# A change to a kernel

A Trainium2 kernel in raw Bass. Each change is traced through the code before it is run; then its result is given, and at the end why.

## The inputs

From the reference program:

~~~python
D_MODEL = 1024
BATCH = 1
SEQ = 256
DEPTH = 2
MIX_WIDTH = D_MODEL
HEAD_DIM = 64
ATTN_WIDTH = D_MODEL // 2
N_Q_HEADS = ATTN_WIDTH // HEAD_DIM
N_KV_HEADS = N_Q_HEADS // 4
KV_WIDTH = N_KV_HEADS * HEAD_DIM
WINDOW = 128
BLOCK = 128
ROPE_THETA = 500000.0
ROPE_DIM = HEAD_DIM // 4
CONV_WIDTH = D_MODEL // 4
CONV_K = 3
POOL_WIDTH = D_MODEL // 4
POOL_WINDOWS = (2, 4, 8, 16)
POOL_GROUP = POOL_WIDTH // len(POOL_WINDOWS)
IN_WIDTH = ATTN_WIDTH + 2 * KV_WIDTH + 3 * CONV_WIDTH + POOL_WIDTH
IN_SPLITS = (ATTN_WIDTH,
             ATTN_WIDTH + KV_WIDTH,
             ATTN_WIDTH + 2 * KV_WIDTH,
             ATTN_WIDTH + 2 * KV_WIDTH + CONV_WIDTH,
             ATTN_WIDTH + 2 * KV_WIDTH + 2 * CONV_WIDTH,
             ATTN_WIDTH + 2 * KV_WIDTH + 3 * CONV_WIDTH)
PEER_HEADS = 8
PEER_NKEYS = 128
PEER_EXPERTS = PEER_NKEYS * PEER_NKEYS
PEER_QDIM = 256
PEER_TOPK = 16
PEER_CHUNK = 128
EPS = 1e-6
MASK_VALUE = -1e30
DEPTH_2 = 1
MIX_WIDTH_2 = D_MODEL
def setup_inputs(seed=0):
    out = dict(first_inputs(seed))
    for name, value in second_inputs(seed + 1).items():
        if name != "x":
            out[name + "_2"] = value
    return out
def setup_inputs(seed=0):
    import zlib
    import numpy as np
    out = dict(_drawn_inputs(seed))
    spreads = {}
    factors = {'norm1_g': 3.465,
     'norm2_g': 3.67,
     'q_norm_g': 8.0,
     'k_norm_g': 8.0,
     'attn_sink': 8.0,
     'mix_norm_w_2': 2.824,
     's5_lambda_re_2': 64.0,
     's5_lambda_im_2': 37.752,
     's5_log_dt_2': 38.032,
     's5_b_re_2': 52.384,
     's5_b_im_2': 52.056,
     's5_c_re_2': 54.224,
     's5_c_im_2': 52.008,
     'ssd_conv_b_2': 6.32,
     'ssd_d_2': 168.807,
     'ssd_norm_w_2': 4.289,
     'xa_norm_w_2': 8.0,
     'mem_norm_w_2': 8.0,
     'ffn_norm_w_2': 4.759,
     'ffn_conv_b_2': 33.946,
     'final_norm_w_2': 21.977}
    for name, (base, spread) in spreads.items():
        noise = np.random.default_rng([zlib.crc32(name.encode()), seed]).standard_normal(out[name].shape)
        drawn = base * np.exp(spread * noise) if base else spread * noise
        out[name] = __import__('jax').numpy.asarray(drawn.astype(out[name].dtype))
    for name, factor in factors.items():
        out[name] = (out[name] * factor).astype(out[name].dtype)
    return out
~~~

## The kernel

This version passes the check below. Parts that the changes do not touch are left out, as marked.

~~~python
import math
from contextlib import ExitStack
import concourse.bass as bass
from concourse import mybir
ALU = mybir.AluOpType
ACT = mybir.ActivationFunctionType
F32 = mybir.dt.float32
F32R = mybir.dt.float32r
I32 = mybir.dt.int32
U32 = mybir.dt.uint32
AX_X = mybir.AxisListType.X
P = 128
T = 256
TT = T // P
D = 1024
KD = D // P
DEPTH = 2
# ... lines 18 to 20 left out
HIGHS = 4
# ... lines 22 to 31 left out
V_OUT = 22
V_XQ, V_XK, V_XV, V_XO = 30, 38, 46, 54
V_FFN, N_FF = 62, 22
# ... lines 35 to 46 left out
W_MIX, W_XA, W_MEM, W_FFN, W_FIN = (_cols(8) for _ in range(5))
# ... lines 48 to 51 left out
W_COLS = _at
_at = 0
C_ID, C_ONE, C_BLK, C_ROT, C_TRI, C_CAUS = (_cols(128) for _ in range(6))
C_IOTA, C_I16, C_INV = _cols(128), _cols(16), _cols(1)
C_COLS = _at
C_MASK, C_CNT = 0, 512
IN_ORDER = (4, 0, 1, 2, 3, 5, 12, 13, 6, 7, 10, 11, 8, 9)
HOISTED = 8
# ... lines 60 to 65 stand in the diff
    if i < 4 * AHEAD - 2:
        return 4 * ((i - 2 * AHEAD) // 2) + 4 + i % 2
    return i
def layer_stream(layer):
    first = layer * PER_LAYER
    units, place = [], {}
    for name, u, n in (("in", U_IN, N_IN), ("out", U_OUT, N_OUT), ("wq", U_WQ, N_WQ)):
        place[name] = len(units)
        units += [first + u + i for i in (IN_ORDER if name == "in" else range(n))]
    place["exp"] = len(units)
    units += [first + U_EXP + expert_unit(i) for i in range(N_EXP)]
    return units, place
def hoisted_units(layer):
    own = [(layer * PER_LAYER + U_ADB + i, 16 + i) for i in range(N_ADB - HOISTED, N_ADB)]
    after = (layer + 1) * PER_LAYER
# ... lines 81 to 85 left out
STREAM = [u for units, _ in PLACES for u in units] + [BASE2 + V_IN + i for i in V_ORDER] + list(range(BASE2 + V_OUT, UNITS))
STARTS = [sum(len(units) for units, _ in PLACES[:n]) for n in range(DEPTH + 1)]
I_IN, I_OUT, I_XQ, I_XK, I_XV, I_XO, I_FFN, I_END = (STARTS[DEPTH] + u for u in (V_IN, V_OUT, V_XQ, V_XK, V_XV, V_XO, V_FFN, UNITS2))
# ... lines 89 to 91 left out
    def mark(self, ins, name):
        self.n[name] = self.n.get(name, 0) + 1
        ins.then_inc(self.sems(name), 1)
# ... lines 95 to 97 left out
    def wait(self, name, value):
        self.eng.wait_ge(self.sems(name), value)
def program(nc, wstream, consts, mixconst, crow, xT, memT, pos, vec2, s5b, s5c, wglu, wdt, out):
    ctx = ExitStack()
    with ctx:
# ... lines 103 to 116 left out
        HF, HR = two("normed", [P, KD, 2 * T])
        sb("pad_work", [P, 16])
        H, H_LO, H_HI = HF[:, :, T:2 * T], HR[:, :, T:2 * T], HR[:, :, 0:T]
        WK, WK_LO = two("work", [P, 2, D])
        HOT = nc.alloc_sbuf_tensor_at("one_hots", [P, HIGHS, D], F32, offset=-(-nc.sbuf_base // 32) * 32)
        RING_HI = sb("ring_hi", [P, HIGHS, D], F32R)
        H32 = WK[:, :, :].rearrange("p a (k t) -> p (a k) t", t=T)
        X = sb("residual", [P, KD, T])
        CST = sb("consts_sb", [P, C_COLS])
        PK = sb("pool_and_keys", [P, 512])
        S1G = sb("scale_gain", [P, 16])
        RS = sb("rstd", [P, 3, T])
        RT = sb("token_rstd", [P, 4])
# ... lines 130 to 132 left out
        PS = ctx.enter_context(nc.psum_tensor("banks", [P, 8, 512], F32))
# ... lines 134 to 137 left out
        units_used = ctx.enter_context(nc.semaphore("units_used"))
# ... lines 139 to 141 left out
        def S(name):
            if name not in named:
                named[name] = pools[0][len(named)]
            return named[name]
# ... lines 146 to 151 left out
        def col(t, c):
            return t[:, c:c + 1]
        ident = CST[:, C_ID:C_ID + P]
        ones = CST[:, C_ONE:C_ONE + P]
# ... lines 156 to 162 left out
        class Arena:
# ... lines 164 to 181 left out
            def split(self, *shape):
# ... lines 183 to 192 left out
        def used(u):
            return u + 1
        class Tiles:
# ... lines 196 to 204 left out
            def linear(self, pe, u0, n, hi, lo, s0, behind=None):
                for i in range(n):
                    if behind and i >= 4:
                        pe.wait_ge(S("x_mixed"), i - 3)
# ... lines 209 to 212 left out
                    pe.wait_ge(S("split"), s0 + i + 1)
# ... lines 214 to 251 left out
        def split_high(act, u, fresh):
            arrived(act.eng, u)
            if not fresh:
                act.eng.wait_ge(units_used, u - HIGHS + 1)
            act.mark(act.eng.activation(RING_HI[:, u % HIGHS, :], RING[:, u % SLOTS, :], ACT.Copy), "high")
        def split_low(v, u, n):
            v.wait("high", n + 1)
            v.mark(v.eng.tensor_tensor(RING_LO[:, u % SLOTS, :], RING[:, u % SLOTS, :],
                                       RING_HI[:, u % HIGHS, :].bitcast(F32), ALU.subtract), "split")
        def operand_high(act, hi, full, n, ready, name):
            for k in range(n):
                act.wait(ready, k + 1)
                act.mark(act.eng.activation(hi[:, k, :], full[:, k, :], ACT.Copy), name)
        def operand_low(v, lo, full, hi, n, name, done):
            for k in range(n):
                v.wait(name, k + 1)
                v.mark(v.eng.tensor_tensor(lo[:, k, :], full[:, k, :], hi[:, k, :].bitcast(F32), ALU.subtract), done)
# ... lines 269 to 274 left out
        def norm_squares(act, src, sq, name):
            act(nc.scalar.activation(sq, src, ACT.Square), name + "_squares")
        def norm_sum(pe, sq, n, name, bank=1):
            pe.wait_ge(S(name + "_squares"), 1)
            for k in range(n):
                mm = pe.matmul(PS[:, bank, 0:T], ones, sq[:, k, :], start=(k == 0), stop=(k == n - 1))
            mm.then_inc(S(name + "_sum"), 1)
        def norm_inverse(v, width, name, bank=1):
            v.wait(name + "_sum", 1)
            v(nc.vector.tensor_scalar(RS[:, 0, :], PS[:, bank, 0:T], 1.0 / width, EPS, ALU.mult, ALU.add),
              name + "_var")
            v(nc.vector.reciprocal(RS[:, 1, :], RS[:, 0, :]), name + "_inverse")
        def norm_root(act, name):
            act.wait(name + "_inverse", 1)
            act(nc.scalar.activation(RS[:, 2, :], RS[:, 1, :], ACT.Sqrt), name + "_rstd")
        def norm_apply(v, dst, src, gain, shift, name):
            v.wait(name + "_rstd", 1)
            v(nc.vector.tensor_tensor(dst, src, RS[:, 2:3, :].to_broadcast([P, KD, T]), ALU.mult),
              name + "_scaled")
            for k in range(KD):
                if shift is None:
                    i = nc.vector.tensor_scalar(dst[:, k, :], dst[:, k, :], col(gain, k), None, ALU.mult)
                else:
                    i = nc.vector.tensor_scalar(dst[:, k, :], dst[:, k, :], col(gain, k), col(shift, k),
# ... lines 299 to 311 stand in the diff
        def token_root(act):
            act.wait("x_sum", 1)
            act.mark(nc.scalar.activation(RT[:, 0:2], PS[:, 1, 0:2], ACT.Sqrt, bias=EPS_COL, scale=1.0 / D), "x_std")
        def token_inverse(v):
            v.wait("x_std", 1)
            v.mark(nc.vector.reciprocal(RT[:, 2:4], RT[:, 0:2]), "x_rstd")
        def keep_busy(pe, n):
            for _ in range(n):
# ... lines 320 to 331 stand in the diff
        def flow_low(v, dst, shift, k):
            v.wait("h_high", k + 1)
            if shift is None:
                i = nc.vector.tensor_tensor(H_LO[:, k, :], dst[:, k, :], H_HI[:, k, :].bitcast(F32), ALU.subtract)
            else:
                i = nc.vector.scalar_tensor_tensor(H_LO[:, k, :], dst[:, k, :], col(shift, k),
                                                   H_HI[:, k, :].bitcast(F32), ALU.add, ALU.subtract)
            v.mark(i, "h_low")
        def norm_flow(v, dst, gain, shift):
            flow_scaled(v, dst, gain, 0)
            flow_scaled(v, dst, gain, 1)
            for k in range(KD):
                flow_low(v, dst, shift, k)
                if k + 2 < KD:
                    flow_scaled(v, dst, gain, k + 2)
        def high_flow(act, src, shift):
            for k in range(KD):
                act.wait("h_scaled", k + 1)
                if shift is None:
                    i = nc.scalar.activation(H_HI[:, k, :], src[:, k, :], ACT.Copy)
# ... lines 352 to 360 stand in the diff
                    pe.matmul(dst, w_hi[:, o], H_HI[:, k, :], start=(first and k == 0), stop=False, skip_group_check=True)
                    pe.matmul(dst, w_hi[:, o], H_LO[:, k, :], start=False, stop=False, skip_group_check=True)
                    mm = pe.matmul(dst, w_lo[:, o], H_HI[:, k, :], start=False, stop=(k == KD - 1),
                                   skip_group_check=True)
                    if k == KD - 1:
                        mm.then_inc(units_used, 1)
# ... lines 367 to 383 left out
        with nc.Block() as block:
            @block.sync
            def _(sp):
# ... lines 387 to 396 left out
                sp.dma_start(X[:, :, :], xT).then_inc(S("x_loaded"), 16)
# ... lines 398 to 432 left out
            def _(dve):
# ... lines 434 to 456 left out
                LV = LVS[:, 0, :]
# ... lines 458 to 460 left out
                v.wait("rstd_spread", 1)
                v.wait("split", PRE)
        end_of_block()
        a = Arena()
        V2 = a(W_COLS)
# ... lines 466 to 479 left out
        for layer in range(DEPTH):
            S_IN, S_OUT, S_WQ, S_EXP = (STARTS[layer] + PLACES[layer][1][n] for n in ("in", "out", "wq", "exp"))
            S_END = S_EXP + N_EXP
            LV = LVS[:, layer, :]
# ... lines 484 to 491 left out
            QS, QI, KEY_ROWS = a(20), a(20), a(2, P)
            SC = a(16, T)
            MX, NMX, ESK, SUM = a(16), a(16), a(16), a(16)
# ... lines 495 to 505 left out
            with nc.Block() as block:
# ... lines 507 to 526 left out
                def _(pool):
                    pool.memset(VP, 0.0).then_inc(S("cleared"), 1)
                    pool.memset(CU, 0.0).then_inc(S("cleared"), 1)
                    pool.memset(PU, 0.0).then_inc(S("cleared"), 1)
                @block.tensor
                def _(pe):
                    def unit(i):
                        if i >= 3:
                            pe.wait_ge(S("z_copied"), i - 2)
                        pe.wait_ge(S("split"), i - PRE + 1)
                        unit_product(pe, PS[:, 2 + i % 3, 0:T], S_IN + i, H_HI, H_LO).then_inc(units_used, 1)
# ... lines 538 to 653 left out
                    for k, ready, n in ((6, "pool_low", 1), (7, "pool_low", 2), (0, "mix_low", 1), (1, "mix_low", 2),
                                        (2, "mix_low", 3), (4, "conv_low", 1), (5, "conv_low", 2), (3, "mix_low", 4)):
                        o = slice(k * P, (k + 1) * P)
                        pe.wait_ge(S(ready), n)
                        for i in range(PRE):
                            if k == 6:
# ... lines 660 to 663 left out
                                pe.wait_ge(S("split"), N_IN + i - PRE + 1)
# ... lines 665 to 672 left out
                    for i in range(PRE, N_OUT):
                        pe.wait_ge(S("x_mixed"), i - PRE + 1)
                        pe.wait_ge(S("split"), N_IN + i - PRE + 1)
# ... lines 676 to 681 left out
                def _(sc):
# ... lines 683 to 686 left out
                    def drain(i):
                        sc.wait_ge(units_used, used(S_IN + i))
                        src = PS[:, 2 + i % 3, 0:T]
                        if i < VALUES:
                            gain = L_KG if i == 0 else L_QG
# ... lines 692 to 700 left out
                    def exponentials(j):
# ... lines 702 to 704 left out
                        for i in range(4 * j, 4 * j + 4):
                            act.mark(sc.activation(SC[:, i, :], SC[:, i, :], ACT.Exp, bias=NMX[:, i:i + 1],
                                                   scale=QI[:, i:i + 1], accum_out=SUM[:, i:i + 1]), "exps")
# ... lines 708 to 715 left out
                    act.wait("cleared", 3)
# ... lines 717 to 764 left out
                    for i in range(2):
                        act.mark(sc.activation(MIX_HI[:, 6 + i, :], PS[:, 5, i * T:(i + 1) * T], ACT.Copy,
                                               scale=LV[:, L_PSC + i:L_PSC + i + 1]), "pool_high")
# ... lines 768 to 779 left out
                def _(dve):
# ... lines 781 to 866 left out
                    v.wait("cleared", 3)
# ... lines 868 to 889 left out
                        v(dve.tensor_scalar(CY[:, i, :], CU[:, i, 0:T], w[0], None, ALU.mult), "conv")
# ... lines 891 to 896 left out
                    dve.wait_ge(units_used, used(S_IN + CONV_B))
# ... lines 898 to 903 left out
                    dve.wait_ge(units_used, used(S_IN + CONV_B + 1))
# ... lines 905 to 916 left out
                    for i in range(N_OUT):
                        dve.wait_ge(units_used, used(S_OUT + i))
# ... lines 919 to 929 left out
                    v.wait("x_mixed", N_OUT)
                    v.wait("rstd_spread", 1)
# ... lines 932 to 968 left out
            with nc.Block() as block:
# ... lines 970 to 989 left out
                def _(pe):
                    tiles = Tiles()
                    tiles.n = PRE
                    def keys(h):
                        pe.wait_ge(S("q_copied"), 2 * h + 2)
                        if h >= 2:
                            pe.wait_ge(S("keys_copied"), h - 1)
                        for m in range(4):
                            tt, half = m // 2, m % 2
# ... lines 999 to 1003 left out
                    for h in range(1, 8):
                        for i in range(PRE if h == 1 else 2 * h, 2 * h + 2):
                            b = tiles.bank_after(pe, "q_copied")
                            pe.wait_ge(S("split"), i - PRE + 1)
                            unit_product(pe, PS[:, b, 0:T], S_WQ + i, H_HI, H_LO).then_inc(units_used, 1)
# ... lines 1009 to 1011 left out
                    def ahead():
                        for p in range(AHEAD):
                            if p >= 2:
                                pe.wait_ge(S("ahead_gelu"), p - 1)
                            for e in range(2):
# ... lines 1017 to 1021 left out
                                if u >= E0:
                                    pe.wait_ge(S("split"), S0 + u - E0 + 1)
# ... lines 1024 to 1047 left out
                    for g in range(GROUPS):
                        pe.wait_ge(S("gated"), g + 1)
                        if g >= 4:
                            pe.wait_ge(S("g_copied"), g - 3)
# ... lines 1052 to 1060 left out
                def _(sc):
# ... lines 1062 to 1064 left out
                    for k in range(KD):
                        act.wait("h_low", k + 1)
# ... lines 1067 to 1073 left out
                    for i in range(N_WQ):
                        sc.wait_ge(units_used, used(S_WQ + i))
# ... lines 1076 to 1082 left out
                    def ahead_gelu(p):
                        sc.wait_ge(units_used, used(S_EXP + 2 * p + 1))
# ... lines 1085 to 1130 left out
                    act.wait("g_copied", GROUPS)
# ... lines 1132 to 1143 left out
                def _(dve):
# ... lines 1145 to 1204 left out
                    v.wait("q_copied", N_WQ)
# ... lines 1206 to 1228 left out
                    v.wait("g_copied", GROUPS)
                    v.wait("reloaded0", 16)
                    dve.wait_ge(units_used, used(E0 + N_SPLIT - 2))
# ... lines 1232 to 1236 left out
                    v.wait("split", highs + PRE)
            end_of_block()
            with nc.Block() as block:
# ... lines 1240 to 1277 left out
                def _(pe):
                    def made_before(pe, i, r):
                        if i >= V0 + PRE or i < V0:
                            pe.wait_ge(S("split"), r * SLOTS + (i + 1 - V0 - PRE))
# ... lines 1282 to 1324 left out
                def _(sc):
                    def high(i, r):
                        u = S_EXP + i
                        sc.wait_ge(loaded[u % SLOTS], 16 * (u // SLOTS + 1) + 16 * r)
                        sc.wait_ge(units_used, r * SLOTS + (u - HIGHS + 1))
# ... lines 1330 to 1334 left out
                    def e_high(j, s):
                        sc.wait_ge(S("weighted"), j)
                        sc.activation(E_HI[:, s, :], E[:, s, :], ACT.Copy).then_inc(S("e_high"), 1)
# ... lines 1338 to 1393 left out
                    for n in range(2):
                        for tt in range(TT):
                            if n + tt < 2:
                                act.wait("y_bank", 2 * n + tt + 1)
# ... lines 1398 to 1408 left out
                def _(dve):
                    def low(i, r):
                        u = S_EXP + i
                        dve.wait_ge(S("high"), r * SLOTS + (i + 1 - V0 - PRE))
                        dve.tensor_tensor(RING_LO[:, u % SLOTS, :], RING[:, u % SLOTS, :],
                                          RING_HI[:, u % HIGHS, :].bitcast(F32), ALU.subtract).then_inc(S("split"), 1)
                    def weight_ahead(p):
                        if p >= 2:
                            dve.wait_ge(S(f"reloaded{p % 3}"), 16 * (p // 3 + p % 3 // 2))
                        if p >= 2:
                            dve.wait_ge(units_used, used(S_EXP + V0 + 2 * (p - 2) + 1))
# ... lines 1420 to 1569 left out
                    for k in range(KD):
                        if k % 2 == 0:
                            v.wait("y_turned", k // 2 + 1)
                        v.mark(dve.scalar_tensor_tensor(X[:, k, :], PS[:, k // 2, (k % 2) * T:(k % 2 + 1) * T],
                                                        MOD[:, 40 + k:41 + k], X[:, k, :], ALU.mult, ALU.add), "x_done")
                    token_inverse(v)
                    v.wait("rstd_spread", 1)
# ... lines 1577 to 1595 left out
        XP = HOT.rearrange("p a b -> p (a b)")[:, 0:14 * (T + 3)].rearrange("p (c t) -> p c t", c=14)
        a.at = tab_at
        SYQ = a(6, T)
        a.passing()
        mix_at = a.at
        MIX = a(8, T)
# ... lines 1602 to 1607 stand in the diff
                stream(sp, I_IN + SLOTS, I_XQ + SLOTS)
            @block.gpsimd
            def _(pool):
                for t in (XP, XD):
                    pool.memset(t, 0.0).then_inc(S("cleared"), 1)
            @block.tensor
            def _(pe):
                def project(i):
# ... lines 1616 to 1618 left out
                    for k in range(KD):
                        if i == 0:
                            pe.wait_ge(S("h_scaled"), k + 1)
                        mm = pe.matmul(PS[:, 2 + i % 3, 0:T], RING[:, (I_IN + i) % SLOTS, k * P:(k + 1) * P], H[:, k, :],
# ... lines 1623 to 1793 left out
                pe.wait_ge(S("split"), PRE)
# ... lines 1795 to 1799 left out
                for tt in range(TT):
                    mm = pe.matmul(PS[:, 6, tt * P:(tt + 1) * P], RT[:, 2 + tt:3 + tt].to_broadcast([P, P]), ident,
                                   start=True, stop=True)
                mm.then_inc(S("y_spread"), 1)
                for k in range(2, KD):
                    out_group(k)
                for i in range(PRE, 8):
                    if i >= 4:
                        pe.wait_ge(S("x_mixed"), i - 3)
# ... lines 1809 to 1819 stand in the diff
                act.wait("cleared", 2)
                def drain(i):
                    sc.wait_ge(units_used, used(I_IN + i))
                    src = PS[:, 2 + i % 3, 0:T]
                    if i < FIRST_C:
                        act.mark(sc.activation(ZU[:, i, :], src, ACT.Copy), "drained")
                    elif i < FIRST_Z:
                        c = CHANNELS[i - FIRST_C]
                        sc.activation(XP[:, c, 3:3 + T], src, ACT.Copy)
                        act.mark(sc.activation(XC[:, c, :], src, ACT.Copy, scale=V2[:, W_CW + 42 + c:W_CW + 43 + c]),
# ... lines 1830 to 1837 left out
                def activate(n):
                    c = CHANNELS[n]
                    act.wait("convolved", n + 1)
                    act.mark(sc.activation(XC[:, c, :], XC[:, c, :], ACT.Silu, bias=V2[:, W_CB + c:W_CB + c + 1]), "xbc")
                def square_y(i):
                    act.wait("gated_y", i + 1)
                    act.mark(sc.activation(SYQ[:, i, :], MIX[:, 2 + i, :], ACT.Square), "y_squares")
# ... lines 1845 to 1847 left out
                act(sc.activation(S3, S2, ACT.Exp, scale=-1.0), "dt_exp")
# ... lines 1849 to 1873 left out
                act.wait("convolved", 14)
                split_high(act, I_OUT, True)
                split_high(act, I_OUT + 1, True)
                drain(19)
                split_high(act, I_OUT + 2, True)
                drain(20)
                split_high(act, I_OUT + 3, True)
# ... lines 1881 to 1889 left out
                act.mark(sc.activation(MIX_HI2[:, 0:2, :], MIX[:, 0:2, :], ACT.Copy), "s5_high")
                act(sc.activation(RT[:, 0:1], EPS_COL, ACT.Sqrt), "root_table")
                square_y(5)
                act.wait("y_sum", 1)
                act.mark(sc.activation(RT[:, 0:2], PS[:, 1, 0:2], ACT.Sqrt, bias=EPS_COL, scale=1.0 / (6 * P)), "y_std")
                for i in range(6):
# ... lines 1896 to 1904 stand in the diff
                v = Steps(dve, S)
                for k in range(KD):
                    flow_scaled(v, H, V2[:, W_MIX:W_MIX + 8], k)
                mag = C8[5]
                def turn(j):
# ... lines 1910 to 1914 left out
                def run(j):
                    decay = mag[:, j:j + 1].to_broadcast([P, T])
# ... lines 1917 to 1925 left out
                def segment(n):
                    v.wait("rows", n + 1)
                    c = n // 3
                    for m in range(4):
                        h = 4 * (n % 3) + m
                        v.mark(dve.scalar_tensor_tensor(SEG[:, c, h, :], PS[:, 5 - 5 * (n % 2), m * P:(m + 1) * P],
                                                        ACS[:, c, h:h + 1], causal, ALU.subtract, ALU.add), "segs")
# ... lines 1933 to 2032 left out
                split_low(v, I_OUT + 1, 1)
                weight_x(2)
                weight_x(3)
                split_low(v, I_OUT + 2, 2)
                gate_y(0)
                split_low(v, I_OUT + 3, 3)
# ... lines 2039 to 2044 left out
                v.mark(dve.tensor_tensor(MIX_LO[:, 0:2, :], MIX[:, 0:2, :], MIX_HI2[:, 0:2, :].bitcast(F32),
                                         ALU.subtract), "s5_low")
                gate_y(5)
                v.wait("y_std", 1)
                v.mark(dve.reciprocal(RT[:, 2:4], RT[:, 0:2]), "y_rstd")
                v.wait("y_spread", 1)
                def normed(i):
                    v.mark(dve.scalar_tensor_tensor(MIX[:, 2 + i, :], MIX[:, 2 + i, :], V2[:, W_SN + i:W_SN + i + 1],
# ... lines 2053 to 2055 left out
                for i in range(6):
                    v.wait("mix_high", i + 1)
                    v.mark(dve.tensor_tensor(MIX_LO[:, 2 + i, :], MIX[:, 2 + i, :], MIX_HI2[:, 2 + i, :].bitcast(F32),
                                             ALU.subtract), "mix_low")
                    if i + 2 < 6:
                        normed(i + 2)
# ... lines 2062 to 2071 stand in the diff
        a.passing()
        MEM = a(8, T)
        MN_HI, MN_LO = a(8, T, dt=F32R), a(8, T, dt=F32R)
        SQ2 = a(8, T)
        QX, KX = a(8, T), a(8, T)
        OX_HI, OX_LO = a(8, T, dt=F32R), a(8, T, dt=F32R)
# ... lines 2078 to 2085 stand in the diff
            def _(sp):
                sp.dma_start(MEM, memT).then_inc(S("mem"), 16)
                stream(sp, I_XQ + SLOTS, I_FFN + SLOTS)
# ... lines 2089 to 2095 stand in the diff
                            pe.wait_ge(S("q_copied"), i - 3)
                        else:
                            pe.wait_ge(S("k_scaled"), i - K0 - 3)
                    ready(i)
                    hi, lo = (H_HI, H_LO) if i < K0 else (MN_HI, MN_LO)
                    unit_product(pe, PS[:, UNIT_BANKS[i % 4], 0:T], I_XQ + i, hi, lo).then_inc(units_used, 1)
                def values(k):
                    ready(V0 + k)
# ... lines 2104 to 2113 left out
                def scores(h):
# ... lines 2115 to 2117 left out
                    for qt in range(TT):
                        for k in range(2):
                            mm = pe.matmul(PS[:, h % 2, qt * T:(qt + 1) * T], QX[:, 2 * h + k, qt * P:(qt + 1) * P],
                                           KX[:, 2 * h + k, :], start=(k == 0), stop=(k == 1))
                    mm.then_inc(S("scored"), 1)
                def turn(h):
                    pe.wait_ge(S("probs"), h + 1)
                    if h >= 2:
                        pe.wait_ge(S("turned_copied"), h - 1)
                    for mt in range(TT):
                        for qt in range(TT):
# ... lines 2129 to 2141 stand in the diff
                pe.wait_ge(S("mem_low"), KD)
                pe.wait_ge(S("q_copied"), 8)
                for i in range(K0, V0):
                    project(i)
                    if i >= K0 + 2 and i % 2 == 0:
                        scores((i - K0 - 2) // 2)
# ... lines 2148 to 2171 left out
                ready(O0 + PRE - 1)
                for k in range(KD):
                    o = slice(k * P, (k + 1) * P)
                    pe.wait_ge(S("o_low"), k + 1)
                    for i in range(PRE):
                        w_hi, w_lo = parts_of(I_XO + i)
# ... lines 2178 to 2181 left out
                        if k == KD - 1:
                            mm.then_inc(units_used, 1)
                for i in range(PRE, 8):
                    if i >= 4:
                        pe.wait_ge(S("x_mixed"), i - 3)
# ... lines 2187 to 2211 stand in the diff
                act.mark(sc.activation(MEM_COL, PS[:, 7, 0:2], ACT.Copy), "mem_column")
                for i in range(K0, O0 - 1):
                    split_high(act, I_XQ + i + HIGHS, False)
                    if i in (11, 13, 15, 17):
                        h = (i - 11) // 2
                        act.wait("maxed", h + 1)
# ... lines 2218 to 2224 stand in the diff
                        act.wait("probs_turned", h + 1)
                        act.mark(sc.activation(PTX[:, h, :, :].rearrange("p a b -> p (a b)"), PS[:, 2 + h % 2, :],
                                               ACT.Copy), "turned_copied")
                for n in range(2):
                    for mt in range(TT):
                        if n + mt < 2:
                            act.wait("v_bank", 2 * n + mt + 1 if n == 0 else 3)
                        else:
                            sc.wait_ge(units_used, used(I_XV + 7))
                        act.mark(sc.activation(VX[:, mt, n * 512:(n + 1) * 512], PS[:, 4 + 2 * n + mt, :], ACT.Copy,
                                               scale=MEM_COL[:, mt:mt + 1]), "values")
                for c in range(8):
                    act.wait("attended", c + 1)
                    act.mark(sc.activation(OX_HI[:, c, :], PS[:, c % 4, 0:T], ACT.Copy), "o_high")
                    if c == 3:
# ... lines 2240 to 2254 stand in the diff
                                                    MN_HI[:, k, :].bitcast(F32), ALU.mult, ALU.subtract), "mem_low")
                for i in range(O0 - 1):
                    if i == 1:
                        norm_inverse(v, D, "mem", bank=6)
                    if K0 <= i < V0:
                        if i == K0:
                            v.wait("mem_rstd", 1)
# ... lines 2262 to 2274 stand in the diff
                        v.wait("exps", 2 * h + 2)
                        v(dve.reciprocal(SUM[:, 2 * h:2 * h + 2], SUM[:, 2 * h:2 * h + 2]), "inverse")
                        v(dve.tensor_tensor(EX[:, 2 * h:2 * h + 2, :], EX[:, 2 * h:2 * h + 2, :],
                                            SUM[:, 2 * h:2 * h + 2].unsqueeze(2).to_broadcast([P, 2, T]), ALU.mult),
                          "probs")
                for c in range(8):
# ... lines 2281 to 2298 stand in the diff
        with nc.Block() as block:
            @block.sync
            def _(sp):
                stream(sp, I_FFN + SLOTS, I_END)
                for k in range(0, KD, 2):
                    sp.wait_ge(S("h_scaled"), KD + k + 2)
                    sp.dma_start(out[:, k:k + 2, :], H[:, k:k + 2, :]).then_inc(S("stored"), 16)
# ... lines 2306 to 2332 stand in the diff
                    u = down(f - 1, u)
                u = down(N_FF - 1, u)
                assert u == I_END
                for k in range(KD):
                    sum_chunk(pe, k)
                spread_rstd(pe)
# ... lines 2339 to 2352 stand in the diff
                    if 3 * f + 4 < 3 * N_FF:
                        split_high(act, I_FFN + 3 * f + 4, False)
                    act.wait("hidden", f + 1)
                    act.mark(sc.activation(F_HI[:, f % 2, :], F[:, f % 2, :], ACT.Copy), "hidden_high")
                    for i in (5, 6):
                        if 3 * f + i < 3 * N_FF:
                            split_high(act, I_FFN + 3 * f + i, False)
                act(sc.activation(RT[:, 0:1], EPS_COL, ACT.Sqrt), "root_table")
                for k in range(KD):
                    square_chunk(act, k, "x_done")
                token_root(act)
# ... lines 2364 to 2393 stand in the diff
                            v.wait("spread", k // 2 + 1)
                        else:
                            dve.wait_ge(units_used, I_END)
                    v.mark(dve.tensor_tensor(X[:, k, :], PS[:, 4 + k // 2, (k % 2) * T:(k % 2 + 1) * T],
                                             X[:, k, :], ALU.add), "x_done")
                token_inverse(v)
                v.wait("rstd_spread", 1)
                for k in range(KD):
                    flow_scaled(v, H, V2[:, W_FIN:W_FIN + 8], k)
def tables():
# ... lines 2404 to 2419 left out
    for qt in range(TT):
        far = np.abs((i + qt * P)[:, None] - t[None]) > 128
        m[:, C_MASK + qt * T:C_MASK + (qt + 1) * T] = np.where(far, NEG, 0.0)
# ... lines 2423 to 2536 left out
~~~

## The check

Each version is built for the chip and then run in the instruction-level simulator with its race detector on. The run must end, and the outputs must be finite and agree with the reference within bounds. A version can fail by a data race, a semaphore race, a deadlock, NaN or inf, wrong values, a read of memory that it has not written, or a refusal by the build. The simulator fills memory that was never written with NaN and refuses most reads of bytes that still belong to an earlier tile.

## Change 1, to the kernel above

~~~diff
--- before.py
+++ after.py
@@ -60,6 +60,7 @@
 HOIST_AT = 14
 PREPARE_AT = 34
 PRE = 3
+LEAD = PRE + 1
 def expert_unit(i):
     if i < 2 * AHEAD:
         return i if i < 2 else 2 * i - 2 - i % 2
@@ -299,13 +300,19 @@
                                                 ALU.mult, ALU.add)
                 v.mark(i, name + "_applied")
             v.wait(name + "_applied", KD)
-        def square_chunk(act, k, ready):
+        def square_chunk(act, k, ready, squares=H):
             act.wait(ready, k + 1)
-            act.mark(nc.scalar.activation(H[:, k, :], X[:, k, :], ACT.Square), "x_squares")
-        def sum_chunk(pe, k):
+            act.mark(nc.scalar.activation(squares[:, k, :], X[:, k, :], ACT.Square), "x_squares")
+        def gained_high(act, k, gain):
+            act.mark(nc.scalar.activation(H_HI[:, k, :], X[:, k, :], ACT.Copy, scale=col(gain, k)), "h_high")
+        def gained_low(v, k, gain):
+            v.wait("h_high", k + 1)
+            v.mark(nc.vector.scalar_tensor_tensor(H_LO[:, k, :], X[:, k, :], col(gain, k), H_HI[:, k, :].bitcast(F32),
+                                                  ALU.mult, ALU.subtract), "h_low")
+        def sum_chunk(pe, k, squares=H):
             pe.wait_ge(S("x_squares"), k + 1)
             for tt in range(TT):
-                mm = pe.matmul(PS[:, 1, tt:tt + 1], H[:, k, tt * P:(tt + 1) * P], ones[:, 0:1],
+                mm = pe.matmul(PS[:, 1, tt:tt + 1], squares[:, k, tt * P:(tt + 1) * P], ones[:, 0:1],
                                start=(k + tt == 0), stop=(k == KD - 1), skip_group_check=True)
             if k == KD - 1:
                 mm.then_inc(S("x_sum"), 1)
@@ -320,12 +327,14 @@
                 pe.matmul(PS[:, 7, 0:T], ident, CST[:, 0:T], start=True, stop=True)
         def spread_rstd(pe):
             keep_busy(pe, 1)
+            token_rows(pe)
+            keep_busy(pe, 1)
+        def token_rows(pe):
             pe.wait_ge(S("x_rstd"), 1)
             for tt in range(TT):
                 mm = pe.matmul(PS[:, 0, tt * P:(tt + 1) * P], RT[:, 2 + tt:3 + tt].to_broadcast([P, P]), ident,
                                start=True, stop=True)
             mm.then_inc(S("rstd_spread"), 1)
-            keep_busy(pe, 1)
         def flow_scaled(v, dst, gain, k):
             v.mark(nc.vector.scalar_tensor_tensor(dst[:, k, :], X[:, k, :], col(gain, k), PS[:, 0, 0:T],
                                                   ALU.mult, ALU.mult), "h_scaled")
@@ -352,9 +361,11 @@
                 else:
                     i = nc.scalar.activation(H_HI[:, k, :], src[:, k, :], ACT.Identity, bias=col(shift, k))
                 act.mark(i, "h_high")
-        def unit_group(pe, units, outs, starts):
+        def unit_group(pe, units, outs, starts, before_chunk=(None, None)):
             for k in range(KD):
                 o = slice(k * P, (k + 1) * P)
+                if k == before_chunk[0]:
+                    before_chunk[1](pe)
                 pe.wait_ge(S("h_low"), k + 1)
                 for u, dst, first in zip(units, outs, starts):
                     w_hi, w_lo = parts_of(u)
@@ -1602,6 +1613,7 @@
         MIX_HI2 = rounded(seg_at, 8, T)
         MIX_LO = rounded(mix_at, 8, T)
         FIRST_C, FIRST_Z = 2, 16
+        FIRST_Q_BANKS = (6, 7, 2)
         with nc.Block() as block:
             @block.sync
             def _(sp):
@@ -1809,11 +1821,15 @@
                     pe.wait_ge(S("split"), i + 1)
                     unit_product(pe, PS[:, 2 + i % 4, 0:T], I_OUT + i, MIX_HI2, MIX_LO).then_inc(units_used, 1)
                     if i == PRE:
-                        sum_chunk(pe, 0)
-                    sum_chunk(pe, i - 2)
-                sum_chunk(pe, 6)
-                sum_chunk(pe, 7)
-                spread_rstd(pe)
+                        sum_chunk(pe, 0, H32)
+                    sum_chunk(pe, i - 2, H32)
+                pe.wait_ge(S("split"), 8 + PRE)
+                pe.wait_ge(S("x_mixed"), 5)
+                def last_sums(pe):
+                    sum_chunk(pe, 6, H32)
+                    sum_chunk(pe, 7, H32)
+                unit_group(pe, range(I_XQ, I_XQ + PRE), [PS[:, b, 0:T] for b in FIRST_Q_BANKS], (True,) * PRE,
+                           (6, last_sums))
             @block.scalar
             def _(sc):
                 act = Steps(sc, S)
@@ -1896,9 +1912,9 @@
                     act.wait("normed", i + 1)
                     act.mark(sc.activation(MIX_HI2[:, 2 + i, :], MIX[:, 2 + i, :], ACT.Copy), "mix_high")
                 for i in range(8):
-                    if i + HIGHS < 8 + PRE:
-                        split_high(act, I_OUT + i + HIGHS, False)
-                    square_chunk(act, i, "x_mixed")
+                    split_high(act, I_OUT + i + HIGHS, False)
+                    square_chunk(act, i, "x_mixed", H32)
+                    gained_high(act, i, V2[:, W_XA:W_XA + 8])
                 token_root(act)
             @block.vector
             def _(dve):
@@ -2062,10 +2078,13 @@
                 for i in range(8):
                     dve.wait_ge(units_used, used(I_OUT + i))
                     v.mark(dve.tensor_tensor(X[:, i, :], PS[:, 2 + i % 4, 0:T], X[:, i, :], ALU.add), "x_mixed")
-                    if i + HIGHS < 8 + PRE:
+                    if i:
+                        gained_low(v, i - 1, V2[:, W_XA:W_XA + 8])
+                    if i < 7:
                         split_low(v, I_OUT + i + HIGHS, i + HIGHS)
+                gained_low(v, 7, V2[:, W_XA:W_XA + 8])
+                split_low(v, I_OUT + 7 + HIGHS, 7 + HIGHS)
                 token_inverse(v)
-                v.wait("rstd_spread", 1)
         end_of_block()
         a = Arena()
         a.at = keep
@@ -2078,8 +2097,11 @@
         VX = a(2, D)
         EX = a(8, T)
         MX, NMX, SUM, MEM_COL = a(8), a(8), a(8), a(2)
+        Q_SCALE, Q_SCALE_NEG = a(2), a(2)
         PTX = a(4, 2, T)
         UNIT_BANKS = (4, 5, 2, 3)
+        def q_bank(i):
+            return FIRST_Q_BANKS[i] if i < PRE else UNIT_BANKS[i % 4]
         K0, V0, O0 = 8, 16, 24
         with nc.Block() as block:
             @block.sync
@@ -2089,7 +2111,8 @@
             @block.tensor
             def _(pe):
                 def ready(i):
-                    pe.wait_ge(S("split"), i - PRE + 1)
+                    if i >= LEAD:
+                        pe.wait_ge(S("split"), i - LEAD + 1)
                 def project(i):
                     if i >= 4:
                         if i < K0 + 4:
@@ -2129,13 +2152,13 @@
                             mm = pe.transpose(PS[:, 2 + h % 2, mt * T + qt * P:mt * T + (qt + 1) * P],
                                               EX[:, 2 * h + qt, mt * P:(mt + 1) * P], ident)
                     mm.then_inc(S("probs_turned"), 1)
-                keep_busy(pe, 3)
-                unit_group(pe, range(I_XQ, I_XQ + PRE), [PS[:, UNIT_BANKS[i], 0:T] for i in range(PRE)], (True,) * PRE)
                 project(PRE)
+                pe.wait_ge(S("q_copied"), 1)
                 norm_sum(pe, SQ2, KD, "mem", bank=6)
                 for i in range(PRE + 1, K0):
                     project(i)
                 pe.wait_ge(S("mem_rstd"), 1)
+                pe.wait_ge(S("q_copied"), 2)
                 for mt in range(TT):
                     mm = pe.matmul(PS[:, 7, mt:mt + 1], RS[:, 2, mt * P:(mt + 1) * P], ident[:, 0:1], start=True, stop=True)
                 mm.then_inc(S("mem_turned"), 1)
@@ -2187,25 +2210,32 @@
                     ready(O0 + i)
                     unit_product(pe, PS[:, 4 + i % 4, 0:T], I_XO + i, OX_HI, OX_LO).then_inc(units_used, 1)
                     if i == PRE:
-                        sum_chunk(pe, 0)
-                    sum_chunk(pe, i - 2)
-                sum_chunk(pe, 6)
-                sum_chunk(pe, 7)
-                spread_rstd(pe)
+                        sum_chunk(pe, 0, H32)
+                    sum_chunk(pe, i - 2, H32)
+                ready(O0 + 8 + PRE - 1)
+                def last_sums(pe):
+                    sum_chunk(pe, 6, H32)
+                    sum_chunk(pe, 7, H32)
+                unit_group(pe, range(I_FFN, I_FFN + PRE), (PS[:, 2, 0:T], PS[:, 2, T:2 * T], PS[:, 3, 0:T]),
+                           (True, False, True), (6, last_sums))
+                token_rows(pe)
             @block.scalar
             def _(sc):
                 act = Steps(sc, S)
-                high_flow(act, H, None)
-                split_high(act, I_XQ + PRE, True)
+                def take_q(i):
+                    sc.wait_ge(units_used, used(I_XQ + i))
+                    act.mark(sc.activation(QX[:, i, :], PS[:, q_bank(i), 0:T], ACT.Copy), "q_copied")
+                    split_high(act, I_XQ + i + HIGHS, False)
+                take_q(0)
                 act.wait("mem", 16)
                 norm_squares(act, MEM, SQ2, "mem")
+                take_q(1)
+                take_q(2)
                 for k in range(KD):
                     act.mark(sc.activation(MN_HI[:, k, :], MEM[:, k, :], ACT.Copy, scale=V2[:, W_MEM + k:W_MEM + k + 1]),
                              "mem_high")
-                for i in range(K0):
-                    sc.wait_ge(units_used, used(I_XQ + i))
-                    act.mark(sc.activation(QX[:, i, :], PS[:, UNIT_BANKS[i % 4], 0:T], ACT.Copy), "q_copied")
-                    split_high(act, I_XQ + i + HIGHS, False)
+                for i in range(PRE, K0):
+                    take_q(i)
                     if i == PRE + 2:
                         norm_root(act, "mem")
                 act.wait("mem_turned", 1)
@@ -2218,7 +2248,7 @@
                         for qt in range(TT):
                             j = 2 * h + qt
                             act.mark(sc.activation(EX[:, j, :], PS[:, h % 2, qt * T:(qt + 1) * T], ACT.Exp,
-                                                   bias=NMX[:, j:j + 1], scale=1.0 / 16, accum_out=SUM[:, j:j + 1]),
+                                                   bias=NMX[:, j:j + 1], scale=Q_SCALE[:, qt:qt + 1], accum_out=SUM[:, j:j + 1]),
                                      "exps")
                     if i in (18, 19, 21, 22):
                         h = (18, 19, 21, 22).index(i)
@@ -2240,15 +2270,17 @@
                         split_high(act, I_XO + PRE, False)
                 act(sc.activation(RT[:, 0:1], EPS_COL, ACT.Sqrt), "root_table")
                 for i in range(8):
-                    if i + HIGHS < 8 + PRE:
-                        split_high(act, I_XO + i + HIGHS, False)
-                    square_chunk(act, i, "x_mixed")
+                    split_high(act, I_XO + i + HIGHS, False)
+                    square_chunk(act, i, "x_mixed", H32)
+                    gained_high(act, i, V2[:, W_FFN:W_FFN + 8])
                 token_root(act)
             @block.vector
             def _(dve):
                 v = Steps(dve, S)
-                norm_flow(v, H, V2[:, W_XA:W_XA + 8], None)
-                split_low(v, I_XQ + PRE, 0)
+                v(dve.tensor_scalar(Q_SCALE, RT[:, 2:4], 1.0 / 16, None, ALU.mult), "q_scale")
+                v(dve.tensor_scalar(Q_SCALE_NEG, Q_SCALE, -1.0, None, ALU.mult), "q_scale")
+                for i in range(PRE):
+                    split_low(v, I_XQ + i + HIGHS, i)
                 for k in range(KD):
                     v.wait("mem_high", k + 1)
                     v.mark(dve.scalar_tensor_tensor(MN_LO[:, k, :], MEM[:, k, :], V2[:, W_MEM + k:W_MEM + k + 1],
@@ -2262,13 +2294,14 @@
                         dve.wait_ge(units_used, used(I_XQ + i))
                         v.mark(dve.tensor_tensor(KX[:, i - K0, :], PS[:, UNIT_BANKS[i % 4], 0:T], RS[:, 2, :], ALU.mult),
                                "k_scaled")
-                    split_low(v, I_XQ + i + HIGHS, i + HIGHS - PRE)
+                    if i >= PRE:
+                        split_low(v, I_XQ + i + HIGHS, i)
                     if i in (10, 12, 14, 16):
                         h = (i - 10) // 2
                         v.wait("scored", h + 1)
                         v(dve.tensor_reduce(MX[:, 2 * h:2 * h + 2], PS[:, h % 2, :].rearrange("p (a b) -> p a b", a=2),
                                             AX_X, ALU.max), "max")
-                        v(dve.tensor_scalar(NMX[:, 2 * h:2 * h + 2], MX[:, 2 * h:2 * h + 2], -1.0 / 16, None, ALU.mult),
+                        v(dve.tensor_tensor(NMX[:, 2 * h:2 * h + 2], MX[:, 2 * h:2 * h + 2], Q_SCALE_NEG, ALU.mult),
                           "maxed")
                     if i in (11, 13, 15, 17):
                         h = (i - 11) // 2
@@ -2281,18 +2314,23 @@
                     v.wait("o_high", c + 1)
                     v.mark(dve.tensor_tensor(OX_LO[:, c, :], PS[:, c % 4, 0:T], OX_HI[:, c, :].bitcast(F32),
                                              ALU.subtract), "o_low")
-                split_low(v, I_XO + PRE, O0)
+                split_low(v, I_XO + PRE, O0 - 1)
                 for i in range(8):
                     dve.wait_ge(units_used, used(I_XO + i))
                     v.mark(dve.tensor_tensor(X[:, i, :], PS[:, 4 + i % 4, 0:T], X[:, i, :], ALU.add), "x_mixed")
-                    if i + HIGHS < 8 + PRE:
-                        split_low(v, I_XO + i + HIGHS, O0 + i + HIGHS - PRE)
+                    if i:
+                        gained_low(v, i - 1, V2[:, W_FFN:W_FFN + 8])
+                    if i < 7:
+                        split_low(v, I_XO + i + HIGHS, O0 + i)
+                gained_low(v, 7, V2[:, W_FFN:W_FFN + 8])
+                split_low(v, I_XO + 7 + HIGHS, O0 + 7)
                 token_inverse(v)
                 v.wait("rstd_spread", 1)
+                v(dve.tensor_copy(RS[:, 2, :], PS[:, 0, 0:T]), "rstd_kept")
         end_of_block()
         a = Arena()
         a.at = keep
-        GP = a(2, T + 2)
+        GV = a(2, 2, T + 2)
         CV = a(2, T)
         a.passing()
         F, F_LO, F_HI = a.split(2, T)
@@ -2306,27 +2344,26 @@
                 sp.wait_ge(S("stored"), 16 * (KD // 2))
             @block.gpsimd
             def _(pool):
-                pool.memset(GP, 0.0).then_inc(S("cleared"), 1)
+                pool.memset(GV, 0.0).then_inc(S("cleared"), 1)
             @block.tensor
             def _(pe):
                 u = I_FFN
                 def up(f, u):
                     if f >= 2:
-                        pe.wait_ge(S("hidden"), f - 1)
+                        pe.wait_ge(S("gv_scaled"), f - 1)
                     for n in range(1 if f == 1 else 0, 2):
-                        pe.wait_ge(S("split"), u + n - I_FFN - PRE + 1)
+                        if u + n >= I_FFN + LEAD:
+                            pe.wait_ge(S("split"), u + n - I_FFN - LEAD + 1)
                         unit_product(pe, PS[:, 2 + f % 2, n * T:(n + 1) * T], u + n, H_HI, H_LO)\
                             .then_inc(units_used, 1)
                     return u + 2
                 def down(f, u):
                     pe.wait_ge(S("hidden_low"), f + 1)
-                    pe.wait_ge(S("split"), u - I_FFN - PRE + 1)
+                    pe.wait_ge(S("split"), u - I_FFN - LEAD + 1)
                     unit_spread(pe, u, F_HI[:, f % 2, :], F_LO[:, f % 2, :], f == 0, f == N_FF - 1,
                                 "spread" if f == N_FF - 1 else None)\
                         .then_inc(units_used, 1)
                     return u + 1
-                keep_busy(pe, 3)
-                unit_group(pe, range(u, u + PRE), (PS[:, 2, 0:T], PS[:, 2, T:2 * T], PS[:, 3, 0:T]), (True, False, True))
                 u += 2
                 for f in range(1, N_FF):
                     u = up(f, u)
@@ -2339,14 +2376,7 @@
             @block.scalar
             def _(sc):
                 act = Steps(sc, S)
-                high_flow(act, H, None)
-                split_high(act, I_FFN + PRE, True)
-                act.wait("cleared", 1)
                 for f in range(N_FF):
-                    sc.wait_ge(units_used, used(I_FFN + (1 if f == 0 else 3 * f)))
-                    if f >= 2:
-                        act.wait("convolved", f - 1)
-                    act.mark(sc.activation(GP[:, f % 2, 2:2 + T], PS[:, 2 + f % 2, 0:T], ACT.Copy), "g_copied")
                     act.wait("convolved", f + 1)
                     act(sc.activation(CV[:, f % 2, :], CV[:, f % 2, :], ACT.Silu,
                                       bias=V2[:, W_FB + f:W_FB + f + 1]), "silu")
@@ -2364,30 +2394,31 @@
             @block.vector
             def _(dve):
                 v = Steps(dve, S)
-                norm_flow(v, H, V2[:, W_FFN:W_FFN + 8], None)
-                split_low(v, I_FFN + PRE, 0)
+                v.wait("cleared", 1)
                 for f in range(N_FF):
                     s = f % 2
-                    v.wait("g_copied", f + 1)
+                    dve.wait_ge(units_used, used(I_FFN + (1 if f == 0 else 3 * f)))
+                    v(dve.tensor_tensor(GV[:, s, :, 2:2 + T], PS[:, 2 + s, :].rearrange("p (a t) -> p a t", a=2),
+                                        RS[:, 2:3, :].to_broadcast([P, 2, T]), ALU.mult), "gv_scaled")
                     for n in range(3):
                         w = V2[:, W_FW + N_FF * n + f:W_FW + N_FF * n + f + 1]
                         if n == 0:
-                            v(dve.tensor_scalar(CV[:, s, :], GP[:, s, 0:T], w, None, ALU.mult), "conv")
+                            v(dve.tensor_scalar(CV[:, s, :], GV[:, s, 0, 0:T], w, None, ALU.mult), "conv")
                         else:
-                            v(dve.scalar_tensor_tensor(CV[:, s, :], GP[:, s, n:n + T], w, CV[:, s, :],
+                            v(dve.scalar_tensor_tensor(CV[:, s, :], GV[:, s, 0, n:n + T], w, CV[:, s, :],
                                                        ALU.mult, ALU.add), "convolved" if n == 2 else "conv")
                     v.wait("silu", f + 1)
                     if f >= 2:
                         dve.wait_ge(units_used, used(I_FFN + 3 * (f - 2) + 4))
-                    v(dve.tensor_tensor(F[:, s, :], CV[:, s, :], PS[:, 2 + s, T:2 * T], ALU.mult), "hidden")
+                    v(dve.tensor_tensor(F[:, s, :], CV[:, s, :], GV[:, s, 1, 2:2 + T], ALU.mult), "hidden")
                     if 3 * f + 4 < 3 * N_FF:
-                        split_low(v, I_FFN + 3 * f + 4, 3 * f + 4 - PRE)
+                        split_low(v, I_FFN + 3 * f + 4, 3 * f + 4 - LEAD)
                     v.wait("hidden_high", f + 1)
                     v.mark(dve.tensor_tensor(F_LO[:, s, :], F[:, s, :], F_HI[:, s, :].bitcast(F32), ALU.subtract),
                            "hidden_low")
                     for i in (5, 6):
                         if 3 * f + i < 3 * N_FF:
-                            split_low(v, I_FFN + 3 * f + i, 3 * f + i - PRE)
+                            split_low(v, I_FFN + 3 * f + i, 3 * f + i - LEAD)
                 for k in range(KD):
                     if k % 2 == 0:
                         if k < KD - 2:
~~~

### Trace

1. Hunks in order.
- `LEAD = PRE + 1` (4).
- `square_chunk`/`sum_chunk` take a `squares` buffer; `gained_high`/`gained_low` write H_HI/H_LO from X times gain; `token_rows` is cut out of `spread_rstd`; `unit_group` gets a hook.
- Second mixer: `FIRST_Q_BANKS` (6, 7, 2); squares go to H32; the first three Q units run at its end; one more split; no rstd spread.
- Cross attention: `Q_SCALE`, `Q_SCALE_NEG`, `take_q`, shifted "split" numbers, the first three FFN units at its end, and RS[:,2] kept.
- FFN: GP becomes GV (2,2,T+2), scaled by RS[:,2]; "gv_scaled" replaces "g_copied"; split numbers use LEAD.

2. Algebra. Q now comes from X times gain without rstd. Scores have the query on the partition, so per-partition `scale=Q_SCALE[:, qt:qt + 1]` = rstd/16 restores it, and RT[:,2:4] holds one token column per tt. NMX = MX * Q_SCALE_NEG over columns 2h and 2h+1, which are qt 0 and 1. The factor is positive, so the max stays the max. For the FFN, the rstd is multiplied in before the convolution and before the bias. The sums are equivalent.

3. Do squares or new operands overwrite something live? H is the second half of HF and H_LO the same half of HR, so old squares in H would collide with H_LO; H32 is a view of WK instead. `gained_high` follows `square_chunk`'s wait for x_mixed k+1, which follows output units, which follow every projection reading H on PE. `gained_low(k)` waits "h_high" k+1, which also orders X's addition on DVE before its read. `unit_group` waits "h_low" k+1 before reading both. Other mixer uses of WK are left out and cannot be judged.

4. Mixer banks. Output units use 2+i%4: i=4 uses bank 2, i=5 bank 3, i=6 bank 4, i=7 bank 5. Is bank 2 free for the third Q unit? `pe.wait_ge(S("x_mixed"), 5)` means i=4 was read. Bank 6 held y_spread, read by `normed` on DVE ahead of every x_mixed, so the same wait covers it. Bank 7 already took `keep_busy` writes at this spot. Sums remain in bank 1, a different bank from any open Q group, so their start flag clears nothing of Q.

5. Mixer splits. Highs 0..3 are units I_OUT..+3; the loop adds i+4, ending at 11 = I_XQ+3. `split_high` for i waits units_used >= I_OUT+i+1, so slot (I_OUT+i+4)%4 is released. `split_low(..., i + HIGHS)` waits high i+5. PE waits split 8+3=11: units through I_OUT+10 = I_XQ+2, reached at DVE i=6. Correct.

6. Can the mixer tail hang? ACT i=7 needs output unit 7 used and x_mixed 8; DVE supplies x_mixed 8 before `gained_low(6)`, which needs h_high 7 from ACT i=6. PE at k=6 waits x_squares 8, supplied by ACT i=7; k=7 waits h_low 8 after h_high 8. ACT `token_root` waits x_sum from the hook, and DVE `token_inverse` waits x_std. No cycle. Removing the "rstd_spread" wait goes with removing its increment.

7. Cross attention start. PE `project(3)` has no split wait; unit I_XQ+3 was split in the previous block. It writes bank 3, while ACT reads banks 6, 7, 2. Before `norm_sum` in bank 6 stands q_copied 1; before bank 7's column turn stands q_copied 2. `project(6)` in bank 2 waits q_copied 3, exactly the third copy. `project(4)` and `project(5)` take banks 4 and 5, untouched in this block; `project(7)` waits q_copied 4 for bank 3.

8. Its split numbers. `take_q(i)` makes the high of I_XQ+i+4 as number i+1; DVE uses n=i. DVE does i=0,1,2 before mem_low and the loop skips them, then i=3..22. `ready(4)` waits 1, `ready(7)` waits 4, `ready(8)` waits 5. ACT takes 1 and 2 before mem_high, needing only old units, so mem_high follows and DVE reaches i=3. `take_q(3)` needs `project(3)`, which PE issues first. `norm_root` after `take_q(5)` needs DVE i=1, which needs mem_sum, already past q_copied 1. No cycle.

9. Tail of that block. I_XO+3 is I_XQ+27, index 23 = O0-1; then I_XO+i+4 is O0+i, ending at 31 = I_FFN+3. `ready(26)` waits 23; `ready(34)` waits 31, which covers I_FFN+2. FFN groups use banks 2 and 3, last read as attended chunks before o_low 8, for which PE has waited. Bank 2's second half starts with False after True cleared its bits, so it overwrites. The Trainium skill's PSUM page gives that rule: where the bit is clear, a flagless matmul overwrites.

10. `token_rows` writes bank 0, whose attended readers also preceded o_low. DVE waits rstd_spread, then copies to RS[:,2,:]. Its earlier users are k_scaled on DVE and the mem turn on PE, which finished before the column that the values needed. The row is written before the FFN's first read.

11. FFN operands. `GV[:, s, :, 2:2 + T]`, the PSUM view and the broadcast are all [P,2,T]; only one tensor input is PSUM, within the Trainium skill's limit for VectorE. The output is SBUF. Pads come from the memset, ordered by `v.wait("cleared", 1)`. Taps read n:n+T within 258 columns. GV grows by 2064 bytes beside a small FFN set.

12. FFN trips. f=0 waits units_used I_FFN+2, already met; PE meanwhile writes bank 3. f=1 waits I_FFN+4, so both halves of bank 3 are ready. `up(2)` waits gv_scaled 1, and that single op reads both halves of bank 2. DVE no longer reads PSUM for "hidden", so releasing there is right. GV reuse at f+2 is ordered on DVE through the chained steps.

13. FFN splits. Unit 4 is index 0, high 1; `down(0)` waits split 1; units 5 and 6 wait 2 and 3. ACT's high of unit 8 needs unit 4 used; `down(0)` needs hidden_low 1, given in f=0. The last unit 65 is index 61, made at f=20 (3f+5). ACT loses GP copies together with their waits; "silu" still waits "convolved" f+1.

14. Named semaphores: the mixer gains h_high/h_low and loses rstd_spread; the pool size is left out.

15. Nothing printed fails. The riskiest access is the write of bank 2 by the early Q group; it is closed by `pe.wait_ge(S("x_mixed"), 5)`. What remains is unseen use of WK and the semaphore pool. The forecast is a pass.

Verdict before the run: it passes the check (chance of passing: 86 in 100).

### Result

The version deadlocked.

~~~text
DeadlockException: Deadlock detected!
simulate(): machine quiescent with 5 timeline(s) still parked — deadlock:
  The program has branches, so an instruction said to be still to come may never run.
  Core 0: SP is stuck at I-17878 (DMACopy, kernel.py:2343): stage1_0 (Sem181) is 8 and must be >= 10. Everything found on this core that adds to it has run; SP I-4846 (DMACopy, kernel.py:1262) is the last in program order.
  Core 0: DVE is stuck at I-20342 (EventSemaphore, just after kernel.py:339): barrier_Pool_Activation_PE_DVE_SP_release (Sem97) is 0 and must be >= 1. PL I-20347 (EventSemaphore) would add 4, but comes 1 instruction after I-20346, where PL is stuck.
  Core 0: ACT is stuck at I-20338 (EventSemaphore, just after kernel.py:321): barrier_Pool_Activation_PE_DVE_SP_release (Sem97) is 0 and must be >= 1. PL I-20347 (EventSemaphore) would add 4, but comes 1 instruction after I-20346, where PL is stuck.
  Core 0: PL is stuck at I-20346 (EventSemaphore, just after kernel.py:2347): barrier_Pool_Activation_PE_DVE_SP_gather (Sem96) is 3 and must be >= 4. SP I-20343 (Drain, just after kernel.py:2343) would add 1, but comes 5 instructions after I-17878, where SP is stuck.
  Core 0: PE is stuck at I-20340 (EventSemaphore, just after kernel.py:327): barrier_Pool_Activation_PE_DVE_SP_release (Sem97) is 0 and must be >= 1. PL I-20347 (EventSemaphore) would add 4, but comes 1 instruction after I-20346, where PL is stuck.
~~~

## Trying a fix

SP is stuck at kernel.py:2343, the output DMA of the FFN block, whose semaphore is 8 and must be at least 10. The wait in front is `sp.wait_ge(S("h_scaled"), KD + k + 2)`, which is 10 at `k = 0`. The `KD` in it counted the eight increments of `norm_flow`, run first in this block. The change deletes that `norm_flow` line on DVE, so the closing `flow_scaled` loop gives the only eight. DVE, ACT, PE and PL are parked only at the closing barrier, which lacks SP's arrival. The wait has to count this loop alone: `k + 2`, so 2, 4, 6, 8. Restoring `norm_flow` would undo the change. The other printed waits for "h_scaled" carry no such offset.

~~~diff
--- before.py
+++ after.py
@@ -2340,5 +2340,5 @@
                 stream(sp, I_FFN + SLOTS, I_END)
                 for k in range(0, KD, 2):
-                    sp.wait_ge(S("h_scaled"), KD + k + 2)
+                    sp.wait_ge(S("h_scaled"), k + 2)
                     sp.dma_start(out[:, k:k + 2, :], H[:, k:k + 2, :]).then_inc(S("stored"), 16)
                 sp.wait_ge(S("stored"), 16 * (KD // 2))
~~~

At count `k + 2` the final loop has written chunks `k` and `k + 1` of H, exactly what the DMA reads, and the last wait of 8 is met. No earlier increment remains in the block that could release a store early. Every other engine had reached the barrier, so a second deadlock is unlikely. The deadlock may have hidden wrong values, as the outputs were never compared, but the moved rstd factors agree algebraically. A pass is likely. Chance of passing: 92 in 100.

The patched version passed the check.

The run confirms that waits of 2, 4, 6 and 8 end the hang and that the outputs then agree with the reference; the patched version was not run on a chip. The patch cures the fault. Each store still waits for both chunks that it reads, so no order is lost, and nothing of the change is given up. The printed lines show no other place to mend.

## Why change 1 failed

The deciding rule comes from the code: a wait for at least a count, on a semaphore that is 0 when its block starts and that no DMA of an earlier block is still to raise, can be met only if the increments of its block reach that count. Before the change, `flow_scaled` ran sixteen times in the FFN block, eight times with W_FFN and eight with W_FIN, so the offset held the stores back until the final output was written.

A chip would be harmed too (not run): the Trainium skill's page on debugging hangs names unsatisfiable semaphore waits as a cause of hangs.

The trace in hindsight. No step visited the SP store loop, which is printed with the kernel although the change does not edit it. Steps 11 to 13 went through the FFN's operands, trips and "split" counts, and step 13 noted that ACT lost the GP copies with their waits. None listed the increments that DVE lost with `norm_flow(v, H, V2[:, W_FFN:W_FFN + 8], None)`. Step 1 did not record that removal either, and step 14 looked at the names of the mixer only.

Looking up each semaphore marked by the removed call would have led to `flow_scaled` and from there to the remaining waiter on SP. Eight marks against waits of 10, 12, 14 and 16 settle the matter.

Step 15's "Nothing printed fails" is therefore false, and the semaphore pool and WK were the wrong residual risks. Steps 6 and 8 looked for a cycle, in the mixer tail and in the cross attention; the FFN hang is not a cycle but a count that is never reached.

To carry over. When a change removes a call that increments a semaphore, recount the increments left in that block against every wait on the name, including unedited waits on other engines whose threshold carries an offset for the removed phase.
